# A change to a kernel

A Trainium2 kernel in raw Bass. Each change is traced through the code before it is run; then its result is given, and at the end why.

## The inputs

From the reference program:

~~~python
D_MODEL = 1024
BATCH = 1
SEQ = 1024
DEPTH = 1
DEC_BATCH = 1
DEC_SEQ = 1024
PAST_LEN = 128
MIX_W = D_MODEL
POOL_W = MIX_W // 2
N_POOL = 4
POOL_GROUP = POOL_W // N_POOL
POOL_WINDOWS = (2, 4, 8, 16)
HEAD_DIM = 64
N_HEADS = (MIX_W - POOL_W) // HEAD_DIM
N_KV = 2
GROUP = N_HEADS // N_KV
Q_W = N_HEADS * HEAD_DIM
KV_W = N_KV * HEAD_DIM
IN_W = POOL_W + Q_W + 2 * KV_W
AX_DIM = HEAD_DIM // 2
ROPE_THETA = 10000.0
GRID_W = 64
Q_BLOCK = 128
D_FF = ((8 * D_MODEL // 3 + 255) // 256) * 256
PLE_DIM = 256
EPS = 1e-6
kernel_name = "hybrid_pool_gqa_axial_encoder"
_drawn_inputs = setup_inputs
def setup_inputs(seed: int = 0) -> dict:
    key = jax.random.key(seed)
    ks = jax.random.split(key, 24)
    f32 = jnp.float32
    def nrm(k, shape, scale):
        return jax.random.normal(k, shape, f32) * scale
    def gain(k, shape):
        return 1.0 + 0.05 * jax.random.normal(k, shape, f32)
    return {
        "x_prompt": nrm(ks[0], (BATCH, SEQ, D_MODEL), 1.0),
        "x_sample": nrm(ks[1], (DEC_BATCH, DEC_SEQ, D_MODEL), 1.0),
        "p_prompt": nrm(ks[2], (DEPTH, BATCH, SEQ, PLE_DIM), 1.0),
        "p_sample": nrm(ks[3], (DEPTH, DEC_BATCH, DEC_SEQ, PLE_DIM), 1.0),
        "ln_mix_pre": gain(ks[4], (DEPTH, D_MODEL)),
        "ln_mix_post": gain(ks[5], (DEPTH, D_MODEL)),
        "w_in": nrm(ks[6], (DEPTH, D_MODEL, IN_W), D_MODEL ** -0.5),
        "pool_w": nrm(ks[7], (DEPTH, N_POOL, POOL_GROUP, POOL_GROUP), POOL_GROUP ** -0.5),
        "pool_scale": gain(ks[8], (DEPTH, POOL_W)),
        "q_norm": gain(ks[9], (DEPTH, HEAD_DIM)),
        "k_norm": gain(ks[10], (DEPTH, HEAD_DIM)),
        "w_out": nrm(ks[11], (DEPTH, MIX_W, D_MODEL), MIX_W ** -0.5),
        "ln_ffn_pre": gain(ks[12], (DEPTH, D_MODEL)),
        "ln_ffn_post": gain(ks[13], (DEPTH, D_MODEL)),
        "w_gate": nrm(ks[14], (DEPTH, D_MODEL, D_FF), D_MODEL ** -0.5),
        "w_up": nrm(ks[15], (DEPTH, D_MODEL, D_FF), D_MODEL ** -0.5),
        "w_down": nrm(ks[16], (DEPTH, D_FF, D_MODEL), D_FF ** -0.5),
        "w_ple_proj": nrm(ks[17], (DEPTH, PLE_DIM, D_MODEL), PLE_DIM ** -0.5),
        "w_ple_gate": nrm(ks[18], (DEPTH, D_MODEL, D_MODEL), D_MODEL ** -0.5),
        "b_ple_gate": nrm(ks[19], (DEPTH, D_MODEL), 0.02),
    }
def setup_inputs(seed=0):
    import zlib
    import numpy as np
    out = dict(_drawn_inputs(seed))
    spreads = {}
    factors = {'q_norm': 8.0, 'k_norm': 8.0, 'b_ple_gate': 29.053}
    for name, (base, spread) in spreads.items():
        noise = np.random.default_rng([zlib.crc32(name.encode()), seed]).standard_normal(out[name].shape)
        drawn = base * np.exp(spread * noise) if base else spread * noise
        out[name] = __import__('jax').numpy.asarray(drawn.astype(out[name].dtype))
    for name, factor in factors.items():
        out[name] = (out[name] * factor).astype(out[name].dtype)
    return out
~~~

## The kernel

This version passes the check below. Parts that the changes do not touch are left out, as marked.

~~~python
from contextlib import ExitStack, contextmanager
import numpy as np
import concourse.bass as bass
from concourse import mybir
F32 = mybir.dt.float32
F32R = mybir.dt.float32r
BF16 = mybir.dt.bfloat16
ALU = mybir.AluOpType
ACT = mybir.ActivationFunctionType
AX = mybir.AxisListType
P = 128
D = 1024
SEQ = 1024
NSEQ = 2
KT = D // P
NT = SEQ // P
POOL_W = 512
NPOOL = 4
WINDOWS = (2, 4, 8, 16)
PAD = 8
HD = 64
NH = 8
# ... lines 23 to 26 left out
IN_W = POOL_W + Q_W + 2 * KV_W
# ... lines 28 to 30 left out
PLE = 256
EPS = 1e-6
CH = 512
NCH = NSEQ * SEQ // CH
PARTS = (8, 8, 6)
PART0 = (0, 8, 16)
NHID = DFF // P
GU = tuple(n // 2 for n in PARTS)
DN = 2
# ... lines 40 to 45 left out
    def by(self, ins, n=1):
# ... lines 47 to 62 left out
def misc_schedule():
# ... lines 64 to 72 left out
    order += [("o", 2 * NH - 2), ("o", 2 * NH - 1)]
    return {k: n for n, k in enumerate(order)}
MISC = misc_schedule()
# ... lines 76 to 84 stand in the diff
    x1t_d = nc.dram_tensor("x1_turned", (NCH, P, KT, CH), F32, kind="Internal").ap()
    h2t_d = nc.dram_tensor("h2_turned", (NCH, P, KT, CH), F32, kind="Internal").ap()
    top = ExitStack()
    with top:
        def sem(name):
            return top.enter_context(nc.semaphore(name))
        def sb(stack, name, shape, dt=F32):
            return stack.enter_context(nc.sbuf_tensor(name, shape, dt))
        ps = top.enter_context(nc.psum_tensor("ps", [P, 8, 512], F32))
# ... lines 94 to 103 left out
        waited = {e: sem(f"waited_{n}") for n, e in enumerate(
            (nc.sync, nc.gpsimd, nc.tensor, nc.scalar, nc.vector))}
        def alone(e):
            e.sem_inc(waited[e], 1)
# ... lines 108 to 121 left out
        raw = sb(one, "raw", [P, 2, IN_W])
        heads = sb(one, "heads", [P, NT, NH, HD])
# ... lines 124 to 147 left out
        wout_a = sb(s_w, "wout_a", [P, 2, KT // 2, D], F32R)
# ... lines 149 to 151 left out
        qh = sb(s_c, "qh", [P, 2, 4, 2, HD])
# ... lines 153 to 160 left out
        wout_b = sb(s_d, "wout_b", [P, 2, KT // 2, D], F32R)
        ct = sb(s_d, "ct", [P, 2, 2, KT, P], F32R)
# ... lines 163 to 168 left out
        gpost = sb(s_d, "gpost", [P, D])
        gffn = sb(s_d, "gffn", [P, D])
        s_d.close()
        s_w.close()
        one.close()
# ... lines 174 to 182 stand in the diff
        yrow = sb(two, "yrow", [P, 4, 256])
        gated = sb(two, "gated", [P, 2, CH])
        prod = sb(two, "prod", [P, 2, CH])
        xres = sb(two, "xres", [P, 2, 2, CH])
        sumsq = sb(two, "sumsq", [P, CH])
        sumhl = sb(two, "sumhl", [P, 2, CH], F32R)
        rnorm = sb(two, "rnorm", [P, CH])
        sqs = sb(two, "sqs", [P, 2, CH])
        two.close()
        S = {n: sem(n) for n in (
            "first_in", "raw_in0", "raw_in1", "strip_in2", "strip_in3", "strip_in4", "strip_in5", "strip_in6",
            "strip_in7", "strip_hi", "strip_split", "xa_in0", "xa_in1", "x_sum", "x_root", "k_sums", "k_root", "q_sums", "q_root", "h_ready",
            "x_turned", "ht_hi", "ht_split", "kv_done", "u_done", "q_done", "v_hi", "k_raw",
            "v_split", "u_out", "q_out", "u_turned", "u_stored", "k_stack", "k_turned", "k_stored",
            "q_rope", "step_v", "step_a", "step_g", "pw_raw", "pw_hi",
            "score_done", "max_done", "exp_done", "p_turned", "p_hi", "p_split", "pv_done",
            "o_out", "misc_done", "misc_free", "qh_ready", "o_parts", "o_added", "m_ready",
            "xd_in0", "xd_in1", "gains_in", "a_turned", "c_hi", "c_split", "mix_c0", "mix_done",
# ... lines 201 to 207 stand in the diff
        DS = lambda i, n=1: bass.ds(i, n)
        def strip_place(k):
            if k < 2 or k >= KT:
                return raw[:, k % 2, 0:(IN_W if k < KT else D)], f"raw_in{k % 2}"
            if k < KT - 3:
                return early[:, k - 2, :], f"strip_in{k}"
            at = (k - KT + 3) * IN_W
# ... lines 215 to 221 left out
        def _(sp):
            def const(dst, src):
                sp.dma_start(dst, src).then_inc(consts_in, 16)
            def rows_in(n, slot):
                sp.dma_start(xs_a[:, slot, :], x[DS(n), :, :].rearrange("t p d -> p (t d)"))\
                    .then_inc(S[f"xa_in{slot}"], 16)
            def strip(k):
                src = w_in[k * P:(k + 1) * P, :] if k < KT else w_out[(k - KT) * P:(k - KT + 1) * P, :]
                dst, name = strip_place(k)
                sp.dma_start(dst, src).then_inc(S[name], 16)
            rows_in(0, 0)
            sp.dma_start(ident[:], ident_d).then_inc(S["first_in"], 16)
            with nc.allow_non_contiguous_dma(reason="gain columns, loaded once"):
                sp.dma_start(gin[:], g_mix_pre.rearrange("(k p) -> p k", p=P)).then_inc(S["first_in"], 16)
                sp.dma_start(qtok[:].rearrange("p h d -> p (h d)").rearrange("p (g n) -> p g n", g=NPOOL),
# ... lines 237 to 248 left out
            with sp.Fori(0, NSEQ) as g:
# ... lines 250 to 252 left out
                with sp.Fori(0, NT // 2 - 1) as i:
                    for j in range(2):
                        t = 2 * i + 2 + j
                        sp.wait_ge(S["h_ready"], g * NT + t - 1)
                        rows_in(g * NT + t, j)
                stage_end(sp)
                for k in range(KT, KT + 6):
# ... lines 260 to 273 stand in the diff
                    sp.wait_ge(S["strip_split"], g * 16 + 2 * KT - 1 + k)
                    strip(k)
                def store(t, c, o):
                    n = g * NT + t
                    sp.wait_ge(S["x1_out"], n + 1)
                    sp.dma_start(x1t_d[DS(c), :, :, o:o + P].rearrange("c p k n -> p (c k) n"),
                                 x1t[:]).then_inc(S["x1_stored"], 16)
                    sp.wait_ge(S["h2_out"], n + 1)
                    sp.dma_start(h2t_d[DS(c), :, :, o:o + P].rearrange("c p k n -> p (c k) n"),
                                 h2t[:]).then_inc(S["h2_stored"], 16)
                for t in range(NT):
                    store(t, 2 * g + t // 4, (t % 4) * P)
                    if t + 2 < NT:
                        sp.wait_ge(S["x1_ready"], g * NT + t + 1)
                        sp.dma_start(xs_d[:, t % 2, :], x[DS(g * NT + t + 2), :, :].rearrange("t p d -> p (t d)"))\
                            .then_inc(S[f"xd_in{t % 2}"], 16)
                    else:
                        sp.wait_ge(S["x1_ready"], g * NT + t + 1)
                        rows_in((g * NT + NT + t % 2) % (NSEQ * NT), t % 2)
                for k in range(KT - 3):
# ... lines 294 to 301 stand in the diff
                sp.dma_start(rawb[:, side, 0:kts * cols].rearrange("p (k n) -> p k n", k=kts), src_a)\
                    .then_inc(S["raw" + "AB"[side]], 16)
            def cols(w, k0, kts, at, n):
                return w[k0 * P:(k0 + kts) * P, DS(at, n)].rearrange("(k p) n -> p k n", p=P)
            def gate_up(b, part):
                with sp.Fori(0, GU[part]) as i:
                    at = i * 256 + PART0[part] * P
                    load(b + i, 0, cols(w_gate, 0, KT, at, 256))
                    load(b + i, 1, cols(w_up, 0, KT, at, 256))
            def down(b, part):
                half = PARTS[part] // 2
                with sp.Fori(0, DN) as i:
                    load(b + i, 0, cols(w_down, PART0[part], half, i * 512, 512))
                    load(b + i, 1, cols(w_down, PART0[part] + half, half, i * 512, 512))
            def ple(b):
                with sp.Fori(0, NPLE) as i:
                    load(b + i, 0, cols(w_pgate, 0, KT, i * 256, 256))
                    load(b + i, 1, cols(w_proj, 0, PLE // P, i * 256, 256))
            def chunk(b, with_ple):
                gate_up(b, 0)
                b = b + GU[0]
                if with_ple:
                    ple(b)
                    b = b + NPLE
                down(b, 0)
                b = b + DN
# ... lines 328 to 336 left out
        def _(pool):
            step = Signal(S["step_g"])
            def go(ins):
                step.by(ins)
                pool.wait_ge(step.sem, step.value)
                alone(pool)
            nc.gpsimd.memset(chan[:], 0.0).then_inc(S["pads_set"], 1)
            with repeat(pool, NSEQ, {step: POOL_STEPS}) as g:
                stages[pool] = (g, 0)
                stage_end(pool)
                def windows(job):
# ... lines 348 to 351 left out
                    lo, hi = 8, 520
                    reach = []
                    for lev in range(grp, -1, -1):
                        reach.insert(0, (lo, hi))
                        d = 2 ** lev // 2 if lev else 0
                        lo, hi = lo - d, hi + d
# ... lines 358 to 370 left out
                    at = 8 if hf == 0 else 512
# ... lines 372 to 376 left out
                    if job >= 1:
                        pool.wait_ge(S["misc_done"], g * NMISC + MISC[("pool", job - 1)] + 1)
                        alone(pool)
                    go(nc.gpsimd.tensor_copy(mt_hl[:, 0, :], m[:, 8:520]))
                    nc.gpsimd.tensor_tensor(mt_hl[:, 1, :], m[:, 8:520], mt_hl[:, 0, :].bitcast(F32),
                                            ALU.subtract).then_inc(S["m_ready"], 1)
                def add_parts(hc):
                    h, half = hc // 2, hc % 2
                    pool.wait_ge(S["misc_free"], g * NMISC + MISC[("o", hc)] + 1)
# ... lines 386 to 400 stand in the diff
                            q_split(h + 1, half)
                    if h:
                        add_parts(2 * h - 2)
                    windows(h)
                    if h:
                        add_parts(2 * h - 1)
# ... lines 407 to 412 stand in the diff
                    pool.dma_start(x2[:, 0, 2 * j:2 * j + 2].bitcast(F32),
                                   h2t_d[DS(c), :, 2 * j:2 * j + 2, :].rearrange("c p k n -> p (c k) n"))\
                        .then_inc(S[f"h2_in{j}"], 16)
            def load_p(c):
                pool.wait_ge(S["pp_turned"], c)
                pool.dma_start(ptok[:], p[DS(c * 4, 4)].rearrange("t p n -> p t n")).then_inc(S["p_in"], 16)
# ... lines 419 to 424 left out
            def store_y(c):
                with pool.Fori(0, NPLE) as i:
                    pool.wait_ge(S["y_out"], c * NPLE + i + 1)
                    pool.dma_start(y[DS(c * 4, 4), :, DS(i * 256, 256)].rearrange("t p n -> p t n"),
                                   yrow[:]).then_inc(S["y_stored"], 16)
            def embedding(c):
# ... lines 431 to 439 stand in the diff
                embedding(c)
                pool.wait_ge(S["doneA"], 2 * (BODIES0 + c * BODIES + GU[0] + NPLE))
                pool.wait_ge(S["h2_split"], 4 * (c + 2))
# ... lines 443 to 445 left out
            pool.wait_ge(S["y_stored"], 16 * NCH * NPLE)
# ... lines 447 to 449 left out
        def _(pe):
            def mm(out, lhs, rhs, start, stop):
                return nc.tensor.matmul(out, lhs, rhs, start=start, stop=stop)
# ... lines 453 to 455 left out
            pe.sem_inc(S["q_done"], 2)
            with pe.Fori(0, NSEQ) as g:
# ... lines 458 to 471 left out
                def first_columns():
                    for k in range(KT):
                        pe.wait_ge(S["strip_split"], g * 16 + k + 1)
                        for out, at, n in ((ps[:, 4, 0:2 * KV_W], POOL_W + Q_W, 2 * KV_W),
# ... lines 476 to 479 left out
                            if k == KT - 1:
                                last.then_inc(S["u_done" if at == 0 else "kv_done"], 1)
# ... lines 482 to 518 left out
                def misc(key):
                    pe.wait_ge(S["misc_free"], g * NMISC + MISC[key])
                def turn_q(h, half):
                    misc(("q", h, half))
                    pe.wait_ge(S["qh_ready"], (g * NH + h) * 2 + half + 1)
                    for t in range(4):
                        last = turn(ps[:, 7, t * P:(t + 1) * P], qh[:, half, t].rearrange("p a d -> p (a d)"))
                    last.then_inc(S["misc_done"], 1)
                def scores(s):
# ... lines 528 to 535 stand in the diff
                            last = mm(ps[:, b + c, :], qs[:, h % 2, u * P:(u + 1) * P],
                                      keys[:, h // GROUP, a, c * 512:(c + 1) * 512], a == 0, a == 1)
                    last.then_inc(S["score_done"], 1)
# ... lines 539 to 547 left out
                def pv(hc, j):
                    h, b = hc // 2, hc % 2
                    pe.wait_ge(S["p_split"], 2 * (g * NSTEP + 4 * hc + 3) + j // 2 + 1)
                    if j == 0 and hc >= 1:
                        pe.wait_ge(S["o_out"], g * 2 * NH + hc)
# ... lines 553 to 558 left out
                def turn_o(hc):
                    misc(("o", hc))
                    pe.wait_ge(S["o_out"], g * 2 * NH + hc + 1)
                    for t in range(4):
                        last = turn(ps[:, 7, t * P:(t + 1) * P], ot[:, t * P:(t + 1) * P])
                    last.then_inc(S["misc_done"], 1)
                def pooled(job):
                    misc(("pool", job))
                    pe.wait_ge(S["m_ready"], g * NH + job + 1)
                    for m, (a, b) in enumerate(((0, 0), (0, 1), (1, 0))):
                        last = mm(ps[:, 7, :], poolw[:, a, job // 2, :], mt_hl[:, b, :], m == 0, m == 2)
                    last.then_inc(S["misc_done"], 1)
# ... lines 571 to 593 left out
                def turn_a(t):
                    n = g * NT + t
                    pe.wait_ge(S["c_split"], n)
                    rows = heads[:, t].rearrange("p h d -> p (h d)")
# ... lines 598 to 618 stand in the diff
                        pe.wait_ge(S["x1_ready"], n + 1)
                        pe.wait_ge(S["h2_out"], n)
                    else:
                        pe.wait_ge(S["h2_ready"], n + 1)
                        pe.wait_ge(S["x1_out"], n + 1)
                    src = (x1, h2)[which]
                    for k in range(KT):
# ... lines 626 to 640 stand in the diff
                stage_end(pe)
            def side(b, sd):
                pe.wait_ge(S["split" + "AB"[sd]], b + 1)
                pe.wait_ge(S[("low_free", "high_free")[sd]], 2 * b)
            def gate_up(b, times, rows=None):
                with pe.Fori(0, times) as i:
                    for sd in range(2):
                        side(b + i, sd)
                        w = wb[:, sd].rearrange("p e (k n) -> p e k n", k=KT)
                        for j in range(2):
                            for k in range(KT):
                                if rows is not None and sd == 0 and j == 0:
                                    pe.wait_ge(S["h2_split"], 4 * rows + k // 2 + 1)
                                for m, (a, e) in enumerate(((0, 0), (0, 1), (1, 0))):
                                    last = mm(ps[:, 2 * sd + j, :], w[:, a, k, j * P:(j + 1) * P],
                                              h2c[:, e, k, :], k == 0 and m == 0, k == KT - 1 and m == 2)
                            last.then_inc(S["done" + "AB"[sd]], 1)
            def down(b, part, tiles, between=None):
                half = PARTS[part] // 2
                for i in range(DN):
                    for sd in range(2):
# ... lines 662 to 666 left out
                        for j in range(4):
                            if sd == 0 and j == 2:
                                pe.wait_ge(S["high_free"], 2 * (b + i))
                            for k in range(half):
                                if i == 0 and j == 0:
                                    pe.wait_ge(S["ff_split"], tiles + sd * half + k + 1)
# ... lines 673 to 677 left out
                            if j % 2:
                                last.then_inc(S["done" + "AB"[sd]], 1)
                    if i == 0 and between:
                        between()
            def token_sums(c):
                pe.wait_ge(S["sum_split"], c + 1)
# ... lines 684 to 701 left out
            def ple(b, c):
                for i in range(NPLE):
                    for sd in range(2):
# ... lines 705 to 707 left out
                        kts = (KT, PLE // P)[sd]
# ... lines 709 to 743 left out
        def _(act):
            copy = lambda out, src, **k: nc.scalar.activation(out, src, ACT.Copy, **k)
# ... lines 746 to 752 left out
            with act.Fori(0, NSEQ) as g:
                stages[act] = (g, 0)
                def strip(k):
                    src, landed = strip_place(k)
                    act.wait_ge(S[landed], strips_landed(g, k))
                    if k < KT:
                        ins = copy(win[:, 0, k, :], src, scale=gin[:, k:k + 1])
                    elif k < KT + 4:
                        ins = copy(wout_a[:, 0, k - KT, :], src)
                    else:
                        ins = copy(wout_b[:, 0, k - KT - 4, :], src)
                    ins.then_inc(S["strip_hi"], 1)
# ... lines 765 to 871 left out
                def post_a(t):
                    n = g * NT + t
                    act.wait_ge(S["mix_done"], 2 * (n + 1))
# ... lines 875 to 885 left out
                def x1_out(t):
# ... lines 887 to 889 left out
                    copy(x1t[:].rearrange("p k n -> p (k n)"), pair(5)).then_inc(S["x1_out"], 1)
                def h2_out(t):
                    n = g * NT + t
                    act.wait_ge(S["h2_turned"], n + 1)
                    act.wait_ge(S["h2_stored"], n * 16)
                    copy(h2t[:].rearrange("p k n -> p (k n)"), pair(5)).then_inc(S["h2_out"], 1)
# ... lines 896 to 909 left out
                h2_out(NT - 2)
                post_b(NT - 1)
                x1_out(NT - 1)
                h2_out(NT - 1)
                stage_end(act)
            def weights(b, sd, n):
                ab = "AB"[sd]
                act.wait_ge(S["raw" + ab], 16 * (b + 1))
                act.wait_ge(S["done" + ab], 2 * b)
                copy(wb[:, sd, 0, 0:n], rawb[:, sd, 0:n]).then_inc(S["hi" + ab], 1)
            def weights(b, sd):
                ab = "AB"[sd]
                act.wait_ge(S["raw" + ab], 16 * (b + 1))
                act.wait_ge(S["done" + ab], 2 * b)
                copy(wb[:, sd, 0], rawb[:, sd]).then_inc(S["hi" + ab], 1)
            def gate_up(b, tile, fn=ACT.Silu):
                for j in range(2):
                    act.wait_ge(S["doneA"], 2 * b + j + 1)
                    act.wait_ge(S["high_free"], 2 * b)
                    nc.scalar.activation(gated[:, j, :], ps[:, j, :], ACT.Silu).then_inc(S["low_free"], 1)
                weights(b + 1, 0)
                for j in range(2):
                    act.wait_ge(S["high_free"], 2 * b + j + 1)
                    copy(ff[:, 0, DS(tile + j), :].rearrange("p k n -> p (k n)"), prod[:, j, :])\
                        .then_inc(S["ff_hi"], 1)
                weights(b + 1, 1)
# ... lines 936 to 938 left out
            def y_rows(c, i):
                act.wait_ge(S["y_turned"], c * NPLE + i + 1)
                act.wait_ge(S["y_stored"], 16 * (c * NPLE + i))
                copy(yrow[:].rearrange("p t n -> p (t n)"), pair(4)).then_inc(S["y_out"], 1)
# ... lines 943 to 946 left out
            def last_down(b, c, ahead):
                for i in range(DN):
# ... lines 949 to 952 left out
                            split_h2(c + 1, j)
                    for q, out in enumerate((gated, prod)):
# ... lines 955 to 961 stand in the diff
                def body(b, i):
                    weights(b, 0)
                    if part == 0:
                        for q in range(2):
                            act.wait_ge(S["doneB"], 2 * (b - 1) + q + 1)
                            copy(ft[:, DS(4 * i + 2 * q, 2), :].rearrange("p k n -> p (k n)"), pair(2 * q))\
                                .then_inc(S[("low_free", "high_free")[q]], 2)
# ... lines 969 to 976 left out
            def x2_pairs(c, i):
                for q in range(2):
                    n = 2 * i + q
                    act.wait_ge(S["x2_ready"], c * 4 + n + 3)
                    copy(x2[:, 0, DS(2 * n, 2), :].rearrange("p k n -> p (k n)"),
                         ft[:, DS(2 * n, 2), :].rearrange("p k n -> p (k n)")).then_inc(S["x2_hi"], 1)
            def embedded_rows(c):
                act.wait_ge(S["sum_done"], c + 1)
                root(rnorm[:], ps[:, 6, :], D).then_inc(S["sum_root"], 1)
                act.wait_ge(S["pp_turned"], c + 1)
                copy(pturn[:, 0].rearrange("p k n -> p (k n)"), pair(4)).then_inc(S["pp_hi"], 1)
            def ple_body(b, c, i, last=False):
                if not last:
                    weights(b + 1, 0)
                for j in range(2):
                    act.wait_ge(S["doneA"], 2 * b + j + 1)
                    act.wait_ge(S["high_free"], 2 * b)
                    nc.scalar.activation(gated[:, j, :], ps[:, j, :], ACT.Sigmoid,
                                         bias=bgate[:, DS(2 * i + j)]).then_inc(S["low_free"], 1)
# ... lines 996 to 1006 left out
            def chunk(b, c, before, ahead=True):
# ... lines 1008 to 1025 left out
                gate_ups(b, GU[2])
                last_down(b + GU[2], c, ahead)
            weights(0, 0)
# ... lines 1029 to 1034 stand in the diff
            chunk(BODIES0 + (NCH - 2) * BODIES, NCH - 1, NCH - 2, False)
            embedded_rows(NCH - 1)
            with act.Fori(0, 2) as i:
# ... lines 1038 to 1041 left out
        def _(dve):
            step = Signal(S["step_v"])
            V = nc.vector
            def go(ins):
                step.by(ins)
                dve.wait_ge(step.sem, step.value)
# ... lines 1048 to 1051 left out
            V.memset(eps[:, 1:2], HD * EPS).then_inc(S["eps_set"], 1)
# ... lines 1053 to 1056 left out
            def head_sums(src, h, done):
                a = tmp_a[:, 0:h, :]
                go(V.tensor_tensor(a, src, src, ALU.mult))
                V.tensor_reduce(small[:, 6:6 + h], a, AX.X, ALU.add).then_inc(done, 1)
            def head_norm_rope(src, h, gain, t, out, rooted, n):
# ... lines 1062 to 1066 left out
                two = lambda ap: ap.rearrange("p h (d e) -> p h d e", e=2)
# ... lines 1068 to 1072 left out
            with repeat(dve, NSEQ, {step: V_STEPS}) as g:
                stages[dve] = (g, 0)
                def strip(k):
                    dve.wait_ge(S["strip_hi"], g * 16 + k + 1)
                    if k < KT:
                        V.scalar_tensor_tensor(out=win[:, 1, k, :], in0=strip_place(k)[0],
                                               scalar=gin[:, k:k + 1], in1=f(win[:, 0, k, :]),
                                               op0=ALU.mult, op1=ALU.subtract).then_inc(S["strip_split"], 1)
                        return
                    w, kk = (wout_a, k - KT) if k < KT + 4 else (wout_b, k - KT - 4)
                    V.tensor_tensor(w[:, 1, kk, :], strip_place(k)[0], f(w[:, 0, kk, :]),
                                    ALU.subtract).then_inc(S["strip_split"], 1)
# ... lines 1085 to 1095 left out
                def project(i, s, ahead, rows=True):
# ... lines 1097 to 1099 left out
                    V.tensor_tensor(values[:, DS(t), :, 1, :].rearrange("p t k d -> p (t k) d"),
                                    ps[:, 4, KV_W:2 * KV_W].rearrange("p (k d) -> p k d", k=NKV),
                                    f(values[:, DS(t), :, 0, :]).rearrange("p t k d -> p (t k) d"),
                                    ALU.subtract).then_inc(S["v_split"], 1)
# ... lines 1104 to 1123 left out
                dve.wait_ge(S["h2_stored"], g * NT * 16)
# ... lines 1125 to 1139 left out
                def o_parts(hc):
                    dve.wait_ge(S["o_added"], g * 2 * NH + hc)
                    dve.wait_ge(S["exp_done"], g * NSTEP + 4 * hc + 4)
                    go(V.reciprocal(recip[:], rowsum[:, 4 * hc:4 * hc + 4]))
                    dve.wait_ge(S["misc_done"], g * NMISC + MISC[("o", hc)] + 1)
                    for e in range(2):
                        last = V.tensor_tensor(
# ... lines 1147 to 1152 stand in the diff
                    h, u = s // NT, s % NT
                    if s + 2 < NSTEP:
                        row_max(s + 2)
                    for half in range(2):
                        dve.wait_ge(S["p_hi"], 2 * (g * NSTEP + s) + half + 1)
                        at = (slice(None), (s // 4) % 2, slice(None), slice(4 * half, 4 * half + 4),
                              slice((u % 4) * P, (u % 4 + 1) * P))
                        V.tensor_tensor(pt[at][:, 1], ps[:, 4 + half, :].rearrange("p (k n) -> p k n", k=4),
                                        f(pt[at][:, 0]), ALU.subtract).then_inc(S["p_split"], 1)
# ... lines 1162 to 1168 left out
                def concat_lo(t, s):
# ... lines 1170 to 1172 left out
                    V.tensor_tensor(ct[:, s, 1, 4:8, :], ps[:, 0, :].rearrange("p (k n) -> p k n", k=4),
                                    f(ct[:, s, 0, 4:8, :]), ALU.subtract).then_inc(S["c_split"], 1)
                def post_a(t):
# ... lines 1176 to 1179 left out
                    V.scalar_tensor_tensor(out=mixn[:], in0=pair(1 + 2 * (t % 2)), scalar=small[:, 6:7],
                                           in1=gpost[:], op0=ALU.mult, op1=ALU.mult)\
                        .then_inc(S["mix_read"], 1)
# ... lines 1183 to 1186 left out
                    dve.wait_ge(S["mix_read"], n + 1)
                    V.tensor_tensor(x1[:], mixn[:], xs_d[:, t % 2, :], ALU.add).then_inc(S["x1_ready"], 1)
                def post_b(t):
                    n = g * NT + t
                    dve.wait_ge(S["x1_root"], n + 1)
                    go(V.reciprocal(small[:, 7:8], small[:, 5:6]))
# ... lines 1193 to 1202 stand in the diff
                    if t + 1 < NT:
                        concat_lo(t + 1, (t + 1) % 2)
                    if t:
                        post_b(t - 1)
                post_a(NT - 1)
                post_b(NT - 1)
                stage_end(dve)
            def weights(b, sd):
                ab = "AB"[sd]
                dve.wait_ge(S["hi" + ab], b + 1)
                V.tensor_tensor(wb[:, sd, 1], rawb[:, sd], f(wb[:, sd, 0]), ALU.subtract)\
                    .then_inc(S["split" + ab], 1)
            def gate_up(b, tile, tiles):
                weights(b + 1, 0)
                for j in range(2):
                    dve.wait_ge(S["low_free"], 2 * b + j + 1)
                    dve.wait_ge(S["doneB"], 2 * b + j + 1)
                    V.tensor_tensor(prod[:, j, :], gated[:, j, :], ps[:, 2 + j, :], ALU.mult)\
                        .then_inc(S["high_free"], 1)
                    dve.wait_ge(S["ff_hi"], tiles + j + 1)
                    V.tensor_tensor(ff[:, 1, DS(tile + j), :].rearrange("p k n -> p (k n)"), prod[:, j, :],
                                    f(ff[:, 0, DS(tile + j), :]).rearrange("p k n -> p (k n)"),
                                    ALU.subtract).then_inc(S["ff_split"], 1)
                weights(b + 1, 1)
# ... lines 1227 to 1229 left out
            def add_rows(b, i, q):
                dve.wait_ge(S["doneB"], 2 * b + q + 1)
                rows = ft[:, DS(4 * i + 2 * q, 2), :].rearrange("p k n -> p (k n)")
                V.tensor_tensor(rows, rows, pair(2 * q), ALU.add)\
                    .then_inc(S[("low_free", "high_free")[q]], 2)
# ... lines 1235 to 1241 left out
            def split_h2(c, j):
                dve.wait_ge(S["h2_hi"], 4 * c + j + 1)
                V.tensor_tensor(h2c[:, 1, 2 * j:2 * j + 2], f(x2[:, 0, 2 * j:2 * j + 2]),
                                f(h2c[:, 0, 2 * j:2 * j + 2]), ALU.subtract).then_inc(S["h2_split"], 1)
            def last_down(b, c, ahead):
                go(V.memset(sumsq[:], 0.0))
                for i in range(DN):
                    weights(b + i + 1, 0)
                    if ahead:
                        for j in (2 * i, 2 * i + 1):
# ... lines 1252 to 1258 stand in the diff
                            go(V.tensor_tensor(sumsq[:], sumsq[:], squares[:, j], ALU.add))
# ... lines 1260 to 1265 stand in the diff
                dve.wait_ge(S["pp_hi"], c + 1)
                V.tensor_tensor(pturn[:, 1].rearrange("p k n -> p (k n)"), pair(4),
                                f(pturn[:, 0]).rearrange("p k n -> p (k n)"), ALU.subtract)\
                    .then_inc(S["pp_split"], 1)
            def x2_pairs(c, i):
# ... lines 1271 to 1282 left out
                for q in range(2):
                    n = 2 * i + q
                    dve.wait_ge(S["x2_hi"], c * 4 + n + 1)
                    V.tensor_tensor(x2[:, 1, DS(2 * n, 2), :], ft[:, DS(2 * n, 2), :],
                                    f(x2[:, 0, DS(2 * n, 2), :]), ALU.subtract).then_inc(S["x2_split"], 1)
            def ple(b, c, end=False):
                def body(b, i, last):
                    if not last:
                        weights(b + 1, 0)
                    for j in range(2):
                        dve.wait_ge(S["low_free"], 2 * b + j + 1)
                        dve.wait_ge(S["doneB"], 2 * b + j + 1)
                        V.tensor_tensor(prod[:, j, :], gated[:, j, :], ps[:, 2 + j, :], ALU.mult)\
                            .then_inc(S["high_free"], 1)
                    dve.wait_ge(S["high_free"], 2 * b + 2)
                    rows = ft[:, DS(2 * i, 2), :]
                    V.tensor_tensor(rows, rows, prod[:], ALU.add).then_inc(S["y_ready"], 1)
# ... lines 1300 to 1304 left out
            def chunk(b, c, before, ahead=True):
# ... lines 1306 to 1309 left out
                else:
                    gate_up(b, 0, tiles)
                    token_sums(before)
                    with repeat(dve, 2, {step: 2}) as i:
                        x2_pairs(before, i)
                        gate_up(b + i + 1, 2 * i + 2, tiles + 2 * i + 2)
                    gate_up(b + 3, 6, tiles + 6)
                    b = b + GU[0]
                    ple(b, before)
                    b = b + NPLE
                down(b, 0)
                b = b + DN
# ... lines 1322 to 1326 left out
            dve.sem_inc(S["x2_ready"], 2)
# ... lines 1328 to 1332 left out
            with repeat(dve, NCH - 2, {step: 15}) as c:
                chunk(BODIES0 + c * BODIES, c + 1, c)
            chunk(BODIES0 + (NCH - 2) * BODIES, NCH - 1, NCH - 2, False)
            token_sums(NCH - 1)
            with repeat(dve, 2, {step: 2}) as i:
                x2_pairs(NCH - 1, i)
            ple(BODIES0 + (NCH - 1) * BODIES, NCH - 1, True)
def rope_tables():
    t = np.arange(SEQ)
    row, col = (t // GRID_W).astype(np.float32), (t % GRID_W).astype(np.float32)
    ax = HD // 2
# ... lines 1344 to 1351 left out
        for side, t0 in enumerate((0, SEQ - PAD)):
# ... lines 1353 to 1356 left out
def kernel(x_prompt, x_sample, p_prompt, p_sample, ln_mix_pre, ln_mix_post, w_in, pool_w, pool_scale,
# ... lines 1358 to 1363 left out
    rows = lambda a, b, n: np.concatenate([np.asarray(a).reshape(NT, P, n), np.asarray(b).reshape(NT, P, n)])
# ... lines 1365 to 1379 left out
~~~

## The check

Each version is built for the chip and then run in the instruction-level simulator with its race detector on. The run must end, and the outputs must be finite and agree with the reference within bounds. A version can fail by a data race, a semaphore race, a deadlock, NaN or inf, wrong values, a read of memory that it has not written, or a refusal by the build. The simulator fills memory that was never written with NaN and refuses most reads of bytes that still belong to an earlier tile.

## Change 1, to the kernel above

~~~diff
--- before.py
+++ after.py
@@ -76,9 +76,9 @@
 NMISC = len(MISC)
 NSTEP = NH * NT
 NCONST = 8
-POOL_STEPS = 2 * sum(n + 5 for n in range(NPOOL)) + 2 * NH
+POOL_STEPS = 2 * sum(n + 5 for n in range(NPOOL)) + 2 * (NH - 1)
 AB_STEPS = 13
-V_STEPS = 136
+V_STEPS = 138
 def encoder_layer(nc, x, p, ident_d, cos_d, sin_d, edge_d, g_mix_pre, g_mix_post, w_in, pool_w,
                   pool_scale, q_norm, k_norm, w_out, g_ffn_pre, g_ffn_post, w_gate, w_up, w_down,
                   w_proj, w_pgate, b_pgate, y):
@@ -174,9 +174,9 @@
         two = ExitStack()
         h2c = sb(two, "h2c", [P, 2, KT, CH], F32R)
         ff = sb(two, "ff", [P, 2, max(PARTS), CH], F32R)
+        rawb = sb(two, "rawb", [P, 2, 8 * 256])
+        x2 = sb(two, "x2", [P, 2, KT, CH], F32R)
         ft = sb(two, "ft", [P, KT, CH])
-        x2 = sb(two, "x2", [P, 2, KT, CH], F32R)
-        rawb = sb(two, "rawb", [P, 2, 8 * 256])
         wb = sb(two, "wb", [P, 2, 2, 8 * 256], F32R)
         ptok = sb(two, "ptok", [P, 4, PLE])
         pturn = sb(two, "pturn", [P, 2, 2, CH], F32R)
@@ -201,7 +201,7 @@
             "m_sum", "m_root", "mix_read", "x1_ready", "x1_sum", "x1_root", "h2_ready", "x1_turned", "x1_out",
             "h2_turned", "h2_hi", "h2_out", "x1_stored", "h2_stored",
             "rawA", "rawB", "hiA", "hiB", "splitA", "splitB", "doneA", "doneB", "low_free",
-            "high_free", "ff_hi", "ff_split", "h2_in0", "h2_in1", "h2_in2", "h2_in3", "h2_split", "squared", "sum_split", "sum_done", "sum_root", "eps_set",
+            "high_free", "ff_hi", "ff_split", "h2_in0", "h2_in1", "h2_in2", "h2_in3", "h2_split", "squared", "memory_free", "sum_split", "sum_done", "sum_root", "eps_set",
             "xres0", "xres1", "x2_ready", "x2_hi", "x2_split", "p_in", "pp_turned", "pp_hi",
             "pp_split", "y_ready", "y_turned", "y_out", "y_stored", "ones_set", "gains_set",
             "pads_set")}
@@ -260,14 +260,12 @@
                     sp.wait_ge(S["strip_split"], g * 16 + (k - KT if k < KT + 2 else k - 2) + 1)
                     strip(k)
                 stage_end(sp)
-                sp.dma_start(gpost[:], g_mix_post.partition_broadcast(P)).then_inc(S["gains_in"], 16)
-                sp.dma_start(gffn[:], g_ffn_pre.partition_broadcast(P)).then_inc(S["gains_in"], 16)
+                for k in range(KT + 6, 2 * KT):
+                    sp.wait_ge(S["strip_split"], g * 16 + k - 1)
+                    strip(k)
                 for t in range(2):
                     sp.dma_start(xs_d[:, t, :], x[DS(g * NT + t), :, :].rearrange("t p d -> p (t d)"))\
                         .then_inc(S[f"xd_in{t}"], 16)
-                for k in range(KT + 6, 2 * KT):
-                    sp.wait_ge(S["strip_split"], g * 16 + k - 1)
-                    strip(k)
                 for k in range(2, KT - 3):
                     strip(k)
                 for k in range(2):
@@ -294,8 +292,6 @@
                     sp.wait_ge(S[strip_place(k)[1]], (g + 1) * (5 if k < 2 else 1) * 16 + 16)
                     alone(sp)
                 stage_end(sp)
-            for t in range(2):
-                sp.wait_ge(S[f"xa_in{t}"], (NSEQ * (NT // 2) + 1) * 16)
             def load(b, side, src_a):
                 sp.wait_ge(S["split" + "AB"[side]], b)
                 kts, cols = src_a.shape[1], src_a.shape[2]
@@ -386,15 +382,12 @@
                     nc.gpsimd.tensor_tensor(heads[:, 4 * half:4 * half + 4, h, :], oparts[:, 0],
                                             oparts[:, 1], ALU.add).then_inc(S["o_added"], 1)
                 def q_split(h, half):
-                    if h:
-                        pool.wait_ge(S["misc_done"], g * NMISC + MISC[("q", h - 1, half)] + 1)
-                        alone(pool)
+                    pool.wait_ge(S["misc_done"], g * NMISC + MISC[("q", h - 1, half)] + 1)
+                    alone(pool)
                     rows = heads[:, 4 * half:4 * half + 4, h, :]
                     go(nc.gpsimd.tensor_copy(qh[:, half, :, 0, :].bitcast(F32R), rows))
                     nc.gpsimd.tensor_tensor(qh[:, half, :, 1, :], rows, qh[:, half, :, 0, :],
                                             ALU.subtract).then_inc(S["qh_ready"], 1)
-                for half in range(2):
-                    q_split(0, half)
                 for h in range(NH):
                     for half in range(2):
                         if h + 1 < NH:
@@ -407,6 +400,8 @@
                 add_parts(2 * NH - 2)
                 add_parts(2 * NH - 1)
                 stage_end(pool)
+                pool.dma_start(gpost[:], g_mix_post.partition_broadcast(P)).then_inc(S["gains_in"], 16)
+                pool.dma_start(gffn[:], g_ffn_pre.partition_broadcast(P)).then_inc(S["gains_in"], 16)
                 stage_end(pool)
             def load_h2(c):
                 for j in range(4):
@@ -431,9 +426,13 @@
                 load_p(c)
                 load_xres(c)
                 store_y(c)
+            pool.wait_ge(S["h2_stored"], CH // P * 16)
+            load_h2(0)
             pool.wait_ge(S["x1_stored"], NSEQ * NT * 16)
             pool.wait_ge(S["h2_stored"], NSEQ * NT * 16)
-            load_h2(0)
+            for t in range(2):
+                pool.wait_ge(S[f"xa_in{t}"], (NSEQ * (NT // 2) + 1) * 16)
+            pool.sem_inc(S["memory_free"], 1)
             pool.wait_ge(S["h2_split"], 4)
             load_h2(1)
             with pool.Fori(0, NCH - 2) as c:
@@ -528,8 +527,8 @@
                     h, u = s // NT, s % NT
                     if s >= 2:
                         pe.wait_ge(S["exp_done"], g * NSTEP + s - 1)
-                    if u == 0:
-                        pe.wait_ge(S["misc_free"], g * NMISC + MISC[("q", h, 1)] + 1)
+                    if u % 4 == 0:
+                        pe.wait_ge(S["misc_free"], g * NMISC + MISC[("q", h, u // 4)] + 1)
                     b = 2 * (s % 2)
                     for a in range(2):
                         for c in range(2):
@@ -598,21 +597,21 @@
                     for k in range(4):
                         last = turn(ps[:, 0, k * P:(k + 1) * P], rows[:, k * P:(k + 1) * P])
                     last.then_inc(S["a_turned"], 1)
-                def mix_half(t, s, c, first):
+                def mix_strip(s, c, k):
+                    wo, kk = (wout_a, k) if k < KT // 2 else (wout_b, k - KT // 2)
+                    for m, (a, b) in enumerate(((0, 0), (0, 1), (1, 0))):
+                        last = mm(ps[:, 1 + 2 * s + c, :], ct[:, s, a, k, :],
+                                  wo[:, b, kk, c * 512:(c + 1) * 512],
+                                  k == 0 and m == 0, k == KT - 1 and m == 2)
+                    if k == KT - 1:
+                        last.then_inc(S["mix_done"], 1)
+                def mix_half(t, s, c):
                     n = g * NT + t
                     if c == 0:
                         pe.wait_ge(S["c_split"], n + 1)
-                        if not first:
-                            pe.wait_ge(S["mix_read"], n - 1)
+                        pe.wait_ge(S["mix_read"], n - 1)
                     for k in range(KT):
-                        if first:
-                            pe.wait_ge(S["strip_split"], g * 16 + KT + k + 1)
-                        wo, kk = (wout_a, k) if k < KT // 2 else (wout_b, k - KT // 2)
-                        for m, (a, b) in enumerate(((0, 0), (0, 1), (1, 0))):
-                            last = mm(ps[:, 1 + 2 * s + c, :], ct[:, s, a, k, :],
-                                      wo[:, b, kk, c * 512:(c + 1) * 512],
-                                      k == 0 and m == 0, k == KT - 1 and m == 2)
-                    last.then_inc(S["mix_done"], 1)
+                        mix_strip(s, c, k)
                 def turn_back(t, which):
                     n = g * NT + t
                     if which == 0:
@@ -626,15 +625,20 @@
                         last = turn(ps[:, 5 + k // 4, (k % 4) * P:(k % 4 + 1) * P], src[:, k * P:(k + 1) * P])
                     last.then_inc(S[("x1_turned", "h2_turned")[which]], 1)
                 turn_a(0)
-                for t in range(NT):
-                    mix_half(t, t % 2, 0, t == 0)
+                turn_a(1)
+                pe.wait_ge(S["c_split"], g * NT + 1)
+                for k in range(KT):
+                    pe.wait_ge(S["strip_split"], g * 16 + KT + k + 1)
+                    for c in range(2):
+                        mix_strip(0, c, k)
+                for t in range(1, NT):
+                    mix_half(t, t % 2, 0)
                     if t + 1 < NT:
                         turn_a(t + 1)
                     if t >= 2:
                         turn_back(t - 2, 1)
-                    mix_half(t, t % 2, 1, False)
-                    if t:
-                        turn_back(t - 1, 0)
+                    mix_half(t, t % 2, 1)
+                    turn_back(t - 1, 0)
                 turn_back(NT - 2, 1)
                 turn_back(NT - 1, 0)
                 turn_back(NT - 1, 1)
@@ -955,7 +959,7 @@
                         act.wait_ge(S[("low_free", "high_free")[q]], 2 * (b + i + 1))
                         nc.scalar.activation(out[:], ft[:, 4 * i + 2 * q:4 * i + 2 * q + 2, :], ACT.Square)\
                             .then_inc(S["squared"], 1)
-                        if q == 0:
+                        if q == i:
                             weights(b + i + 1, 1)
                 act.wait_ge(S["sum_split"], c + 1)
             def down(b, part, c=None):
@@ -1029,6 +1033,7 @@
             for j in range(4):
                 split_h2(0, j)
             weights(0, 1)
+            act.wait_ge(S["memory_free"], 1)
             chunk(0, 0, None)
             with act.Fori(0, NCH - 2) as c:
                 chunk(BODIES0 + c * BODIES, c + 1, c)
@@ -1147,6 +1152,11 @@
                             oparts[:, e], ps[:, 7, :].rearrange("p (t e d) -> p t e d", t=4, e=2)[:, :, e, :],
                             recip[:].unsqueeze(2).to_broadcast([P, 4, HD]), ALU.mult)
                     last.then_inc(S["misc_free"], 1)
+                for half in range(2):
+                    rows = heads[:, 4 * half:4 * half + 4, 0, :]
+                    go(V.tensor_copy(qh[:, half, :, 0, :].bitcast(F32R), rows))
+                    V.tensor_tensor(qh[:, half, :, 1, :], rows, qh[:, half, :, 0, :], ALU.subtract)\
+                        .then_inc(S["qh_ready"], 1)
                 row_max(0)
                 row_max(1)
                 for s in range(NSTEP):
@@ -1193,10 +1203,10 @@
                     dve.wait_ge(S["h2_turned"], n)
                     V.scalar_tensor_tensor(out=h2[:], in0=x1[:], scalar=small[:, 7:8], in1=gffn[:],
                                            op0=ALU.mult, op1=ALU.mult).then_inc(S["h2_ready"], 1)
-                dve.wait_ge(S["gains_in"], 32 * (g + 1))
                 concat_lo(0, 0)
                 for k in range(KT + 4, 2 * KT):
                     strip(k)
+                dve.wait_ge(S["gains_in"], 32 * (g + 1))
                 for t in range(NT):
                     if t:
                         post_a(t - 1)
@@ -1252,7 +1262,8 @@
                             split_h2(c + 1, j)
                     for q in range(2):
                         add_rows(b + i, i, q)
-                    weights(b + i + 1, 1)
+                    if i == 0:
+                        weights(b + i + 1, 1)
                     for q, squares in enumerate((gated, prod)):
                         dve.wait_ge(S["squared"], 4 * c + 2 * i + q + 1)
                         for j in range(2):
@@ -1260,6 +1271,7 @@
                 go(V.tensor_copy(sumhl[:, 0, :], sumsq[:]))
                 V.tensor_tensor(sumhl[:, 1, :], sumsq[:], f(sumhl[:, 0, :]), ALU.subtract)\
                     .then_inc(S["sum_split"], 1)
+                weights(b + DN, 1)
             def token_sums(c):
                 dve.wait_ge(S["sum_root"], c + 1)
                 go(V.reciprocal(rnorm[:], rnorm[:]))
~~~

### Trace

1. Hunks in diff order.
- Constants: `POOL_STEPS` loses 2, `V_STEPS` gains 2.
- Stage two layout: `rawb` and `x2` move ahead of `ft`.
- New semaphore `memory_free`.
- sp, stage D: the gain loads leave, and strips 14 and 15 go ahead of the `xs_d` loads.
- sp: the two `xa_in` waits before `load` go.
- pool: `q_split(0, half)` goes, and its `if h` guard with it. The gain loads arrive after the stage C end.
- pool: `load_h2(0)` is issued after `h2_stored` >= 64. The `x1_stored`, `h2_stored` and `xa_in` waits then precede the `memory_free` increment.
- pe: the `scores` wait is split by half. `mix_strip` is added, and tile 0 runs strip by strip into banks 1 and 2.
- act: the weights move in `last_down`, and a `memory_free` wait precedes `chunk(0, ...)`.
- dve: head 0's `qh` split is added with increments of `qh_ready`. The `gains_in` wait comes later, and `last_down` has its side 1 weights at the end.

2. Step counts. The pool made one `go` per `q_split`, 2*8 = 16. It now makes 2*7 = 14, which `2 * (NH - 1)` gives. The vector engine gains one `go` per half, so 136 + 2 = 138. Both agree. In `last_down` no `go` is added or removed, so `{step: 15}` keeps its meaning.

3. Layout in bytes per partition, from the start of `two`. `h2c` is 2*8*512*4 = 32768 and `ff` the same. `rawb` now occupies 65536 to 81920, `x2` 81920 to 114688 and `ft` 114688 to 131072. `wb` still starts at 131072. The total is unchanged, so there is no space question.

4. Is `x2` or `rawb` written while stage one DMAs still use the bytes? sp's last `rows_in` writes `xs_a` and is no longer awaited before `load(0, ...)`. The store from `x1t` may be in flight when `load_h2(0)` writes `x2`. The places of `xs_a`, `xs_d`, `x1t` and `h2t` are in left-out lines, so the overlap cannot be decided. The DRAM side can: chunk 0 of `h2t_d` is complete after four stores. `h2_out` waits `h2_stored` >= n*16, so only one of those stores is in flight and 64 means four landed.

5. Gain loads on the pool. They are issued after the pool's stage C `stage_end`, as sp's were after its own. The vector engine waits `gains_in` >= 32 for g = 0 and 64 for g = 1, with two DMAs of 16 each per trip. The first gain read, `post_a(0)`, sits in the trip t = 1, after the moved wait. `concat_lo` and `strip` read neither gain. Closed.

6. Strips in stage D. sp waits `strip_split` >= g*16 + 13 for k = 14 and + 14 for k = 15. These are the splits of strips 12 and 13. The vector engine reaches strips 12 to 15 after `concat_lo(0, 0)`, with no wait on `xs_d` or the gains in front. No cycle shows.

7. PE in stage D. `turn_a(0)` waits `c_split` >= 8g, and `turn_a(1)` waits >= 8g + 1, which `concat_lo(0, 0)` gives. Tile 0 then takes k = 0..7 for each bank, with start at k = 0, m = 0 and stop at k = 7, m = 2. Banks 1 and 2 are separate, so interleaving does not let one group's first matmul clear the other's bits (the Trainium skill's PSUM page makes the cleared region one bank). `mix_done` gains 2, as `post_a`'s 2*(n+1) needs. For t = 1, `mix_read` >= 8g + 0 and banks 3 and 4 are used. For t = 2, `mix_read` >= 8g + 1 frees banks 1 and 2. At t = 7 no `turn_a` is issued, and the tail turns remain. Closed.

8. `last_down`. ACT issues `weights(b+1, 1)` after q = 0 when i = 0, and `weights(b+2, 1)` after q = 1 when i = 1. DVE splits the first at i = 0 and the second at the end. ACT's square at i = 1, q = 1 waits only on `high_free` from `add_rows`, which DVE issues before either. No cycle.

9. `scores`. For u = 0 the wait is for ("q", h, 0), and for u = 4 it is for ("q", h, 1). Tiles u = 0..3 read columns 0..511 of `qs`, which is half 0. The split matches `turn_q`, with four tiles per half.

10. Head 0's split, data side. DVE reads `heads[:, 4*half:..., 0, :]` and writes `qh[:, half, :, 0, :]`. `go` waits for that copy before the subtract reads it. All operands are SBUF float32 or a bitcast of it, which is legal on VectorE. Pool overwrites `qh[:, 0]` for head 1 only after `misc_done` for ("q", 0, 0), and `turn_q(0, 0)` has then read it. The data is ordered.

11. The same split, semaphore side. `qh_ready` now has two incrementers. DVE gives increments D0 (half 0) and D1 (half 1). Pool gives P0 for (1, 0), P1 for (1, 1) and so on. For g = 0, the reader `turn_q` waits `S["qh_ready"], (g * NH + h) * 2 + half + 1`: value 1 for (0, 0), 2 for (0, 1), 3 for (1, 0).
Is P0 ordered after D1? Pool's `q_split(1, 0)` waits `misc_done` >= MISC[("q", 0, 0)] + 1. That increment comes from `turn_q(0, 0)`, which waited `qh_ready` >= 1, so D0 only. Nothing in that chain names D1.

12. Trip by hand. DVE: copy half 0, subtract, D0 makes 1. PE: turn (0, 0), `misc_done` + 1. Pool: passes the wait, copies, subtracts, P0. DVE meanwhile: copy half 1, subtract, D1. PE's wait for value 2 is met by D0 + D1, or by D0 + P0 when DVE is late. In the second case `turn_q(0, 1)` reads `qh[:, 1]` with D1's writes still pending.
Could another wait order them? The schedule body is left out. If ("q", 0, 1) stood before ("q", 0, 0), the pool's wait would cover both. The old `scores` wait took ("q", h, 1) as covering both halves, and the new one takes half 0 first, so half 0 is earlier in the schedule. In `q_split` only `misc_done`, `alone` and the pool's own step wait stand before P0. No wait on DVE occurs.

13. Did the earlier code have this? All `qh_ready` increments came from the pool in program order, with a `go` wait between successive subtracts, so value 2 could only mean (0, 1). For later heads this still holds. P1 follows `turn_q(0, 1)`, which waited for value 2. The fault is confined to D1 against P0, once per sequence.

14. Weighing. The unordered pair D1 and P0 against the PE wait for 2 exists on every schedule, in stage C of the first sequence. With usual timing D1 arrives first and values come out right, but the race detector checks order and not luck. The possible overlap of step 4 lies far later and cannot be decided. A data race on `qh[:, 1]` is the consequence of the same gap, but its root is a wait that different increments can meet. The forecast is a semaphore race on `qh_ready`.

Verdict before the run: it fails with a semaphore race (chance of passing: 10 in 100).

### Result

The version failed with a semaphore race.

~~~text
SemaphoreRace: Pool (I-696) increments semaphore 159:qh_ready from 2 to 3 and is not ordered after PE (I-2119)'s wait for it >= 2, which can be met by DVE (I-11378) (incremented it to 2) and also by this update: on hardware the wait may pass after either.
~~~

## Trying a fix

Step 11 found this: PE's wait for `qh_ready` >= 2 is `turn_q(0, 1)`, DVE's update to 2 is D1, and Pool's update from 2 to 3 is P0. Before P0, `q_split(1, 0)` must wait until both DVE increments are counted.

~~~diff
--- before.py
+++ after.py
@@ -383,4 +383,6 @@
                                             oparts[:, 1], ALU.add).then_inc(S["o_added"], 1)
                 def q_split(h, half):
+                    if h == 1 and half == 0:
+                        pool.wait_ge(S["qh_ready"], g * 2 * NH + 2)
                     pool.wait_ge(S["misc_done"], g * NMISC + MISC[("q", h - 1, half)] + 1)
                     alone(pool)
~~~

Each trip adds 2 + 14 = 16 to `qh_ready`, so the new wait for 16g + 2 counts D0 and D1 and no Pool update of that trip. P0 then follows both. DVE issues them without waiting on that Pool step, so no cycle shows. The wait adds no step to `POOL_STEPS`. What remains is a hidden fault, chiefly the undecided overlap of step 4 between early stage two loads and stage one memory. Chance of passing: 80 in 100.

The patched version passed the check.

The run confirms that the added wait on `qh_ready` closes the reported fault; the patched version was not run on a chip. The patch cures it: the first Pool increment follows both DVE increments. It gives up only the overlap of that Pool split with DVE's half 1 split. The cause's "must wait" is too strong: a separate semaphore for DVE would also do. The forecast's "no cycle shows" covers printed lines only.

## Why change 1 failed

The rule, which the simulator's message applies: an increment that a wait for at least a count did not count, and that could stand in for one that it counted, is safe only when it is ordered after that wait, or after the increments which the wait counted. The patch supplies the second kind of order. In the kernel before the change Pool made all the increments, with a `go` wait between successive ones.

The values could be wrong on a chip too: unless a left-out line, such as the one that frees the bank through `misc_free`, holds PE until D1, PE may pass on D0 plus Pool's increment and turn `qh[:, 1]` before DVE has written it. That takes a late DVE, and it was not run on a chip. The Trainium skill's page "Trainium Architecture — The Big Picture" calls the engines independent, synchronised only by semaphores.

The trace in hindsight. Steps 11 and 12 decided it.

Step 10 is false in "The data is ordered": that holds for `qh[:, 0]`, but the wait for 2 does not order PE's read of `qh[:, 1]` after DVE's write, as step 12 shows.

Step 8 is false in "which DVE issues before either": at i = 1 `add_rows` comes after the side 1 weights of i = 0 and before only the last ones. The absence of a cycle there still stands.

Step 13 is too narrow in "The fault is confined to D1 against P0" and in "For later heads this still holds": if PE passes its wait for 2 on D0 and P0, Pool may add P1 while D1 is still pending, so the wait for 3 of `turn_q(1, 0)` can be met without D1. The gap is the same one, and the patched version closes it too.

Step 12 inferred that half 0 precedes half 1 from the `scores` wait, since the schedule body is left out; the message fits that. Step 4's doubt about `x2` and `rawb` over stage one buffers rests on left-out lines. The patched version passed with those moves in place, so the check found no fault in them, though the addresses remain unseen.

To carry over. When part of the work behind a counted semaphore moves to a second engine, check each wait against every increment that it does not count: if that increment could stand in for one that the wait counted, it must be ordered after the wait, or after all the increments that the wait counted. Being ordered after the consumer's wait for an earlier count, as Pool was here, is not enough. Separate semaphores for the two engines also avoid the question.
